# A change to a kernel

A Trainium2 kernel in raw Bass. Each change is traced through the code before it is run; then its result is given, and at the end why.

## The inputs

From the reference program:

~~~python
D_MODEL = 2048
BATCH = 1
SEQ = 512
DEPTH = 1
DEC_BATCH = 8
DEC_SEQ = 4
PAST_LEN = 4096
PAGE_SIZE = 128
MIX_A = D_MODEL // 2
MIX_B = D_MODEL - MIX_A
GDN_HEADS = 8
GDN_DK = MIX_A // GDN_HEADS
GDN_DV = MIX_A // GDN_HEADS
QK_W = GDN_HEADS * GDN_DK
QKV_W = 2 * QK_W + GDN_HEADS * GDN_DV
CONV_W = 4
CHUNK = 64
POOL_WINDOWS = (2, 4, 8, 16)
POOL_GROUPS = len(POOL_WINDOWS)
POOL_CH = MIX_B // POOL_GROUPS
POOL_BUF = max(POOL_WINDOWS) - 1
N_MEM = 256
X_HEADS = 4
X_HEAD_DIM = D_MODEL // X_HEADS
EPS = 1e-6
COL_ZA = QKV_W
COL_A = COL_ZA + GDN_HEADS * GDN_DV
COL_B = COL_A + GDN_HEADS
COL_U = COL_B + GDN_HEADS
COL_ZB = COL_U + MIX_B
IN_COLS = COL_ZB + MIX_B
kernel_name = "hymba_gdn_pool_memxattn_step"
_drawn_inputs = setup_inputs
def setup_inputs(seed: int = 0) -> dict:
    key = jax.random.key(seed)
    ks = jax.random.split(key, 26)
    f32 = jnp.float32
    n_l = DEPTH
    def nrm(k, shape, scale):
        return jax.random.normal(k, shape, f32) * scale
    def gain(k, shape):
        return 1.0 + 0.02 * jax.random.normal(k, shape, f32)
    dt = jnp.exp(jax.random.uniform(ks[11], (n_l, GDN_HEADS), f32, math.log(1e-3), math.log(1e-1)))
    dt_bias = dt + jnp.log(-jnp.expm1(-dt))
    a_log = jnp.log(jax.random.uniform(ks[12], (n_l, GDN_HEADS), f32, 1.0, 16.0))
    return {
        "x_prompt": nrm(ks[0], (BATCH, SEQ, D_MODEL), 1.0),
        "x_sample": nrm(ks[1], (DEC_BATCH, DEC_SEQ, D_MODEL), 1.0),
        "mem_prompt": nrm(ks[2], (BATCH, N_MEM, D_MODEL), 1.0),
        "cache_mem_k": nrm(ks[3], (n_l, DEC_BATCH, N_MEM, X_HEADS, X_HEAD_DIM), 1.0),
        "cache_mem_v": nrm(ks[4], (n_l, DEC_BATCH, N_MEM, X_HEADS, X_HEAD_DIM), 1.0),
        "state_delta": nrm(ks[5], (n_l, DEC_BATCH, GDN_HEADS, GDN_DK, GDN_DV), 0.1),
        "state_conv": nrm(ks[6], (n_l, DEC_BATCH, CONV_W - 1, QKV_W), 1.0),
        "state_pool": nrm(ks[7], (n_l, DEC_BATCH, POOL_BUF, MIX_B), 1.0),
        "norm_mix": gain(ks[8], (n_l, D_MODEL)),
        "w_in": nrm(ks[9], (n_l, D_MODEL, IN_COLS), D_MODEL ** -0.5),
        "conv_w": nrm(ks[10], (n_l, CONV_W, QKV_W), CONV_W ** -0.5),
        "a_log": a_log,
        "dt_bias": dt_bias,
        "gdn_norm": gain(ks[13], (n_l, GDN_DV)),
        "pool_w": nrm(ks[14], (n_l, POOL_GROUPS, POOL_CH, POOL_CH), POOL_CH ** -0.5),
        "pool_scale": gain(ks[15], (n_l, MIX_B)),
        "w_out": nrm(ks[16], (n_l, D_MODEL, D_MODEL), D_MODEL ** -0.5),
        "norm_mem": gain(ks[17], (n_l, D_MODEL)),
        "norm_cross": gain(ks[18], (n_l, D_MODEL)),
        "w_cq": nrm(ks[19], (n_l, D_MODEL, D_MODEL), D_MODEL ** -0.5),
        "w_ck": nrm(ks[20], (n_l, D_MODEL, D_MODEL), D_MODEL ** -0.5),
        "w_cv": nrm(ks[21], (n_l, D_MODEL, D_MODEL), D_MODEL ** -0.5),
        "w_co": nrm(ks[22], (n_l, D_MODEL, D_MODEL), D_MODEL ** -0.5),
        "norm_final": gain(ks[23], (D_MODEL,)),
    }
def setup_inputs(seed=0):
    import zlib
    import numpy as np
    out = dict(_drawn_inputs(seed))
    spreads = {}
    factors = {'gdn_norm': 7.543,
     'pool_scale': 8.0,
     'norm_mem': 2.824,
     'norm_cross': 8.0,
     'norm_final': 2.868}
    for name, (base, spread) in spreads.items():
        noise = np.random.default_rng([zlib.crc32(name.encode()), seed]).standard_normal(out[name].shape)
        drawn = base * np.exp(spread * noise) if base else spread * noise
        out[name] = jnp.asarray(drawn.astype(out[name].dtype))
    for name, factor in factors.items():
        out[name] = (out[name] * factor).astype(out[name].dtype)
    return out
~~~

## The kernel

This version passes the check below. Parts that the changes do not touch are left out, as marked.

~~~python
from contextlib import ExitStack
from dataclasses import dataclass
import numpy as np
import concourse.bass as bass
from concourse import mybir
F32 = mybir.dt.float32
F32R = mybir.dt.float32r
ALU = mybir.AluOpType
ACT = mybir.ActivationFunctionType
AX_X = mybir.AxisListType.X
P = 128
D = 2048
KT = D // P
SEQ = 512
NB, NT = 8, 4
NS = NB * NT
TOK = SEQ + NS
# ... lines 18 to 26 left out
COL_U = COL_A + 2 * HEADS
COL_ZB = COL_U + MIX
WINDOWS = (2, 4, 8, 16)
NG = 4
BUF = 15
EPS = 1e-6
# ... lines 33 to 39 stand in the diff
CSEG = 3 + NT
EXTN = 3 + SEQ + NB * CSEG
YN = EXTN - 3
USEG = BUF + NT
UN = BUF + SEQ + NB * USEG
NTILE = 116
# ... lines 46 to 49 left out
C_SUB = C_UP + T32
C_BLK, C_E16 = C_SUB + P, C_SUB + 2 * P
C_SINCL = C_E16 + BLK
# ... lines 53 to 55 left out
NCONST = C_INV + NG * 16
C_REQ = NCONST
NCONST_ALL = C_REQ + NB * NS
G_MIX, G_MEM, G_CROSS, G_FINAL, G_GDN, G_POOL = 0, 16, 32, 48, 64, 65
NGAIN = 73
NCONV = 4 * NQKV
def constants():
# ... lines 63 to 68 left out
    c[:, C_OWN:C_OWN + T32] = j % T32 // BLK == x // BLK
    c[:, C_UP:C_UP + T32] = (j % T32 < BLK) & (x >= BLK)
    c[:, C_SUB:C_SUB + P] = -1.0 * ((i // BLK == j // BLK) & (i > j))
    c[:, C_BLK:C_BLK + P] = i // BLK == j // BLK
    c[:, C_E16:C_E16 + BLK] = j % BLK == np.arange(BLK)[None, :]
# ... lines 74 to 88 left out
        self.sem, self.left_at = sem, left_at
# ... lines 90 to 94 left out
def build(nc, t):
    with ExitStack() as ctx:
        ARENA, ARENA_END = 16512, 229344
        def sem(name):
            return ctx.enter_context(nc.semaphore(name))
        def put(name, shape, dtype, at):
            return nc.alloc_sbuf_tensor_at(name, [P] + list(shape), dtype, offset=ARENA + 4 * at)
        def area(start, end):
            pos = [start]
            def take(name, shape, dtype=F32):
                n = int(np.prod(shape))
                o = put(name, shape, dtype, pos[0])
                pos[0] += -(-n // 8) * 8
                assert pos[0] <= end, (name, pos[0], end)
                return o
            take.pos = pos
# ... lines 111 to 126 left out
        cst = keep("cst", [NCONST])
# ... lines 128 to 131 left out
        M_W = keep.pos[0]
# ... lines 133 to 135 left out
        ident = cst[:, C_ID:C_ID + P]
        ones = cst[:, C_ONE:C_ONE + P]
        eps_col = cst[:, C_EPS:C_EPS + 1]
        pj = ctx.enter_context(nc.psum_tensor("pj", [P, 4, 512], F32))
        dk = ctx.enter_context(nc.psum_tensor("dk", [P, 4, 512], F32))
# ... lines 141 to 197 left out
        def split_low(dve, stage, j, q):
# ... lines 199 to 204 left out
            dve.tensor_tensor(lo[q][:], w[q][:], high_of(n, q)[:].bitcast(F32), ALU.subtract).then_inc(lo_split, 1)
# ... lines 206 to 235 left out
        take = area(M_W, M_END - 576)
# ... lines 237 to 256 left out
        MEM_PARTS = ((0, 0), (0, 1), (1, 0), (1, 1), (0, 2), (1, 2), (0, 3), (1, 3))
# ... lines 258 to 262 left out
        def x_stats(act, n, src, rows):
# ... lines 264 to 276 left out
            act.activation(stat[0:rows, o + 1:o + 2], stat[0:rows, o:o + 1], ACT.Sqrt, scale=1.0 / D,
# ... lines 278 to 282 left out
        def x_turn(pe, src, drained, slot, part, rows):
            at_least(pe, x_bank, drained)
            for m in range(4):
                k = 4 * part + m
# ... lines 287 to 289 left out
        def x_take_high(act, c, slot, part, dst, lo, rows, g0):
            act.wait_ge(x_turned, c + 1)
            for m in range(4):
                k = 4 * part + m
                a = act.activation(dst[:, k, bass.ds(lo, rows)], dk[:, slot % 3, m * rows:(m + 1) * rows], ACT.Copy,
                                   scale=gain[:, g0 + k:g0 + k + 1])
            a.then_inc(x_high, 1)
        def x_take_low(dve, nhigh, slot, part, hi, dst, lo, rows, g0):
            dve.wait_ge(x_high, nhigh + 1)
            for m in range(4):
                k = 4 * part + m
                a = dve.scalar_tensor_tensor(dst[:, k, bass.ds(lo, rows)], dk[:, slot % 3, m * rows:(m + 1) * rows],
                                             gain[:, g0 + k:g0 + k + 1], hi[:, k, bass.ds(lo, rows)].bitcast(F32),
                                             ALU.mult, ALU.subtract)
# ... lines 304 to 309 left out
        def x_cols_high(act, j, b, rows):
            act.wait_ge(x_scaled, scaled_before(j) + 2 + b)
            for k in range(4 * b, 4 * b + 4):
                a = act.activation(a_hi[:, k, j * P - P:j * P - P + rows], xs_cols[:, k, 0:rows], ACT.Copy,
                                   scale=gain[:, G_MIX + k:G_MIX + k + 1])
            a.then_inc(x_high, 1)
        def x_cols_low(dve, j, b, rows):
# ... lines 317 to 319 left out
            for k in range(4 * b, 4 * b + 4):
                a = dve.scalar_tensor_tensor(a_lo[:, k, at], xs_cols[:, k, 0:rows], gain[:, G_MIX + k:G_MIX + k + 1],
                                             a_hi[:, k, at].bitcast(F32), ALU.mult, ALU.subtract)
            a.then_inc(x_bank, 1)
        def pool_mem(pool):
            for j in range(1, 6):
# ... lines 326 to 329 left out
                for b in range(4):
                    pool.tensor_tensor(xs_cols[:, 4 * b:4 * b + 4, 0:rows], xts[:, 4 * b:4 * b + 4, 0:rows],
                                       rbc[:, 0:rows].unsqueeze(1).to_broadcast([P, 4, rows]), ALU.mult).then_inc(x_scaled, 1)
        def x_block(j):
            return NS if j == 5 else P
        def sp_mem(sp):
            sp.dma_start(xin[0][:], t["mem_prompt"][0, 0:P, :]).then_inc(x_loaded, 16)
            sp.dma_start(cst[:, 0:NFIRST], t["consts"][:, 0:NFIRST]).then_inc(const_loaded, 16)
            for q in range(3):
# ... lines 339 to 341 left out
                if q == 1:
                    sp.dma_start(cst[:, NFIRST:NCONST], t["consts"][:, NFIRST:NCONST]).then_inc(ab_loaded, 16)
# ... lines 344 to 425 left out
        def pe_mem(pe):
# ... lines 427 to 434 left out
            def turn_mem(c):
                def step(pe):
                    block, part = MEM_PARTS[c]
# ... lines 438 to 441 left out
                    x_turn(pe, xin[block], c - 2, c, part, P)
# ... lines 443 to 484 left out
        def take_natural(eng, g, m):
# ... lines 486 to 492 left out
            a = eng.tensor_scalar(o, i, over, None, ALU.mult) if m else eng.activation(o, i, ACT.Copy, scale=over)
            a.then_inc(pj_read, 2)
        def act_mem(act):
# ... lines 496 to 503 left out
            def take_mem(c):
                block, part = MEM_PARTS[c]
                x_take_high(act, c, c, part, hm_hi, block * P, P, G_MEM)
# ... lines 507 to 533 left out
        def dve_mem(dve):
# ... lines 535 to 543 left out
            def take_mem(c):
                block, part = MEM_PARTS[c]
                x_take_low(dve, c, c, part, hm_hi, hm_lo, block * P, P, G_MEM)
# ... lines 547 to 593 left out
        hc = low_area("hc", [4, 5])
        comp = low_area("comp", [CH + 1, BLK])
        xs = low_area("xs", [CH + 1, BLK])
        xt = low_area("xt", [CH + 1, BLK])
        take = area(M_DELTA, M_ROWS)
# ... lines 599 to 607 left out
        u32 = take("u32", [CH, T32])
        uu = take("uu", [CH, P])
        fold = take("fold", [CH, P])
        take("sq_end", [2 * TOK - CH * P])
        t32 = put("t32", [CH, T32], F32, take.pos[0] - 2 * TOK)
        s32 = put("s32", [CH, T32], F32, take.pos[0] - 2 * TOK + CH * T32)
# ... lines 614 to 626 stand in the diff
        sqo_high = put("sqo_high", [TOK], F32R, vbk_at)
        sqo_low = put("sqo_low", [TOK], F32R, vbk_at + TOK)
        sq_split = Reused(x_high, high_before(6))
        take = area(M_B + 10 * TOK, M_B + 16 * TOK)
        s0 = take("s0", [NB, P])
        zraw = take("zraw", [TOK])
# ... lines 633 to 636 left out
        kds = take("kds", [P])
# ... lines 638 to 643 left out
        kd = vbk[:, SEQ:2 * SEQ].rearrange("p (c n) -> p c n", c=CH)
        ds_, dbs, lts, us, ats, rt, tmp, qs_, os_ = (smp[:, i, :] for i in range(9))
        incl = cst[:, C_INCL:C_INCL + P]
        by_block = lambda x: x.rearrange("p (a i) -> p a i", i=BLK)
        S_ = slice(0, NS)
        S2 = slice(0, 2 * NS)
        def per_chunk(x):
            return x.unsqueeze(1).to_broadcast([P, CH, P])
# ... lines 652 to 655 left out
        (qk_silu, vz_silu, sq_done, ssq_done, ln_done, rn_done, d_ready, d_exp, eg_ready, kq_normed, qg_ready,
         dmi_ready, db_ready, kk_done, at_ready, lt_ready, u_ready, kd_ready, v_turned, vb_ready) = (
            sem(n) for n in (
                "qk_silu", "vz_silu", "sq_done", "ssq_done", "ln_done", "rn_done", "d_ready", "d_exp", "eg_ready",
                "kq_normed", "qg_ready", "dmi_ready", "db_ready", "kk_done", "at_ready", "lt_ready",
                "u_ready", "kd_ready", "v_turned", "vb_ready"))
        tt_done, t_next = sem("tt_done"), sem("t_next")
        t0_done, t_ready, ltm_ready, p1_done, p1_ready, tu_done, u_next = (
            sem(n) for n in ("t0_done", "t_ready", "ltm_ready", "p1_done", "p1_ready", "tu_done", "u_next"))
        masked, comp_ready, own_ready, rep_done, sub_step = (
# ... lines 666 to 671 stand in the diff
        (ks_done, r_ready, vn_done, vn_ready, so_done, s_ready, s_stored, ksq_done, qs_ready, rt_step, rt_ready,
         rt_turned, rs_ready, vns_done, vns_ready, vx_ready, os_done, os_ready, s0_scaled, sup_done, s0_new,
         s0_stored) = (sem(n) for n in (
            "ks_done", "r_ready", "vn_done", "vn_ready", "so_done", "s_ready", "s_stored", "ksq_done", "qs_ready",
            "rt_step", "rt_ready", "rt_turned", "rs_ready", "vns_done", "vns_ready", "vx_ready", "os_done", "os_ready",
# ... lines 677 to 683 left out
        take = area(M_W + 4096, M_W + 8192)
# ... lines 685 to 688 left out
        take = area(M_B, M_B + 10 * TOK)
# ... lines 690 to 708 left out
        def pool_rows(pool):
            pool.wait_ge(x_bank, banked_before(6))
            pool.wait_ge(vec_turned, 3)
            pool.memset(comp[:], 0.0)
# ... lines 713 to 726 left out
        def act_rows(act, q):
# ... lines 728 to 732 left out
            if q == 0:
# ... lines 734 to 736 left out
                step(act.activation(head_col[H_, 3:4], head_col[H_, 2:3], ACT.Copy, scale=-1.0))
            if q == 1:
# ... lines 739 to 742 left out
                step(act.activation(r_e[H_, :], r_e[H_, :], ACT.Exp, scale=-1.0))
# ... lines 744 to 750 left out
        def dve_rows(dve, q):
# ... lines 752 to 755 left out
            if q == 0:
                dve.wait_ge(ab_high, 1)
                dve.tensor_tensor(ab[:, :, AB_LOW], ab_f[:], ab[:, :, AB_HIGH].bitcast(F32), ALU.subtract).then_inc(ab_low, 1)
# ... lines 759 to 775 left out
            if q == "sums":
# ... lines 777 to 792 left out
                dve.tensor_tensor(b, a[:, :, P - 1:P].to_broadcast([HEADS, CH, P]), a, ALU.subtract)
                a, b = (r[H_, SEQ:TOK].rearrange("p (c n) -> p c n", c=NB) for r in (r_g, r_egl))
                step(dve.tensor_tensor(b, a[:, :, NT - 1:NT].to_broadcast([HEADS, NB, NT]), a, ALU.subtract))
                assert rd[0] == ROWD_GC
# ... lines 797 to 799 left out
            if q == 3:
                dve.wait_ge(col_turned, 1)
                dve.tensor_copy(cols[:, :, 0:4, :], dk[:, 2, 0:128].rearrange("p (q b h) -> p q b h", q=4, b=4))
                dve.tensor_copy(cols[S_, :, 4, :], dk[S_, 2, 128:160].rearrange("p (q h) -> p q h", q=4)).then_inc(cols_ready, 1)
        rd = [0]
        ROWD_GC = 20
        def pe_cols(pe):
            pe.wait_ge(row_ready, 1)
            for i, r in enumerate((r_g, r_beta, r_egl, r_nb)):
                for b in range(4):
                    pe.transpose(dk[:, 2, i * 32 + b * 8:i * 32 + b * 8 + 8], r[H_, b * P:(b + 1) * P], ident[H_, H_])
                mm = pe.transpose(dk[S_, 2, 128 + i * 8:136 + i * 8], r[H_, SEQ:TOK], ident[H_, H_])
# ... lines 812 to 870 left out
        def act_delta(act, n, q, cast, rows, late_take=lambda: None):
            if q == 3:
# ... lines 873 to 877 left out
                act.activation(vns[NS:2 * NS, :], vns[S_, :], ACT.Copy).then_inc(vns_copied.sem, 1)
            if q == 0:
# ... lines 880 to 897 left out
                act.activation(rn[:, 0:TOK], rn[:, 0:TOK], ACT.Exp, scale=-0.5)
                act.activation(rn[:, TOK:2 * TOK], rn[:, TOK:2 * TOK], ACT.Exp, scale=-0.5,
                               bias=cst[:, C_LNQ:C_LNQ + 1]).then_inc(rn_done, 1)
                act.wait_ge(d_ready, n + 1)
                act.activation(dd[:, 0, 0:SEQ], dd[:, 0, 0:SEQ], ACT.Exp)
                act.activation(ds_[S_, :], ds_[S_, :], ACT.Exp).then_inc(d_exp, 1)
                act.activation(gcb[:], gcb[:], ACT.Exp).then_inc(eg_ready, 1)
            if q == 1:
                cast()
                act.wait_ge(tiles_zero, 1)
                act.wait_ge(lt_ready, n + 1)
                at_least(act, p1_done, NLEV * n)
                for r in range(4):
                    at = slice(r * T32, (r + 1) * T32)
# ... lines 912 to 917 stand in the diff
            if q == 2:
                cast()
                tiles32 = lambda b, m: dk[:, b, 0:CH * m].rearrange("p (c n) -> p c n", c=CH)
                act.wait_ge(p1_done, NLEV * n + 1)
                act.activation(s32[:], tiles32(0, T32), ACT.Copy, scale=-1.0).then_inc(p1_ready, 1)
                late_take()
                act.wait_ge(p1_done, NLEV * n + 2)
                act.activation(s32[:], tiles32(0, T32), ACT.Copy, scale=-1.0).then_inc(p1_ready, 1)
# ... lines 926 to 938 left out
                act.activation(s64[2 * T32:4 * T32, :, :], tiles32(0, 2 * T32)[2 * T32:4 * T32], ACT.Copy, scale=-1.0).then_inc(p1_ready, 1)
                act.wait_ge(tu_done, NLEV * n + 3)
                act.activation(uu[0:2 * T32, :, 2 * T32:4 * T32], tiles32(1, 2 * T32)[0:2 * T32], ACT.Copy).then_inc(u_next, 1)
            if q == 3:
# ... lines 943 to 949 left out
                act.activation(halves(rno), dk[:, 0:2, 0:HALF], ACT.Ln, scale=1.0 / P, bias=eps_col).then_inc(oln_done, 1)
                act.wait_ge(oln_done, n + 1)
                act.activation(rno, rno, ACT.Exp, scale=-0.5).then_inc(rno_ready, 1)
                act.preload_act_table(ACT.Silu)
        CONV_C = 3
        def strip(x, r):
            o, n = (0 if r < 2 else strip_size(r - 2)), strip_size(r)
            return x[:, r % 2, o:o + n].rearrange("p (c j i) -> p c j i", c=CH + 1, j=strip_rows(r))
        def substitute(eng, n):
            for j in range(BLK - 1):
                eng.wait_ge(sub_step, NSUB * n + 2 * j + 1)
                eng.tensor_tensor(xt[:, :, j + 1:BLK], strip(dk, j // 4)[:, :, j % 4, j % 4:],
                                  xs[:, :, j:j + 1].to_broadcast([P, CH + 1, BLK - 1 - j]), ALU.mult).then_inc(sub_step, 1)
                eng.wait_ge(sub_step, NSUB * n + 2 * j + 2)
                eng.tensor_tensor(xs[:, :, j + 1:BLK], xs[:, :, j + 1:BLK], xt[:, :, j + 1:BLK], ALU.add).then_inc(sub_step, 1)
        def start_columns(eng):
            eng.tensor_copy(xs[:], cst[:, C_E16:C_E16 + BLK].unsqueeze(1).to_broadcast([P, CH + 1, BLK])).then_inc(sub_step, 1)
        def dve_delta(dve, n, q, split, conv):
# ... lines 968 to 973 stand in the diff
                dve.wait_ge(sq_done, n + 1)
                dve.wait_ge(sq_split.sem, sq_split.at(4 * n + 1))
                dve.tensor_tensor(sq_low[:], SQ[:], sq_high[:].bitcast(F32), ALU.subtract).then_inc(sq_split.sem, 1)
                split()
                conv()
                at_least(dve, oa_done, n)
                dve.wait_ge(cols_ready, 1)
                dve.tensor_copy(hc[:, :, 0:4], cols[:, :, 0:4, bass.ds(n, 1)].rearrange("p q b o -> p q (b o)"))
                dve.tensor_copy(hc[S_, :, 4:5], cols[S_, :, 4, bass.ds(n, 1)]).then_inc(hc_ready, 1)
# ... lines 983 to 987 left out
                for c in range(CH):
                    dve.tensor_scalar(d_[:, c, :], gcb[:, c * P:(c + 1) * P], hc[:, 0, c:c + 1], 0.0, ALU.subtract, ALU.min)
                dve.tensor_scalar(ds_[S_, :], gcb[S_, SEQ:TOK], hc[S_, 0, 4:5], 0.0, ALU.subtract, ALU.min).then_inc(d_ready, 1)
# ... lines 991 to 993 left out
            if q == 1:
# ... lines 995 to 998 left out
                dve.tensor_tensor(lts[S_, :], dk[S_, 2, 0:NS], dbs[S_, :], ALU.mult).then_inc(lt_ready, 1)
                dve.wait_ge(lt_ready, n + 1)
                dve.tensor_tensor(fold[:], lt[:], per_chunk(cst[:, C_SUB:C_SUB + P]), ALU.mult)
                dve.tensor_tensor(us[S_, :], lts[S_, :], cst[S_, C_SSUB:C_SSUB + NS], ALU.mult).then_inc(masked, 1)
                dve.wait_ge(masked, n + 1)
# ... lines 1004 to 1021 stand in the diff
                substitute(dve, n)
                spread(dve, n)
                dve.wait_ge(v_turned, n + 1)
                dve.tensor_tensor(vb, dk[:, 3, :].rearrange("p (c n) -> p c n", c=CH),
                                  hc[:, 1, 0:4].unsqueeze(2).to_broadcast([P, CH, P]), ALU.mult).then_inc(vb_ready, 1)
# ... lines 1027 to 1034 left out
            if q == 3:
                for c in range(CH):
                    if c > 0:
                        dve.wait_ge(ks_done, 3 * n + c)
                        dve.scalar_tensor_tensor(rr[:], dk[:, 0, 0:P], hc[:, 3, c:c + 1], vb[:, c, :], ALU.mult,
# ... lines 1040 to 1046 left out
                    if c == 2:
                        dve.wait_ge(rt_turned, n + 1)
                        dve.tensor_copy(rs_s[S_, :], dk[S_, 2, P:2 * P]).then_inc(rs_ready, 1)
                    if c == 3:
                        dve.wait_ge(vns_done, n + 1)
                        dve.tensor_copy(vns[S_, :], dk[S_, 0, P:2 * P]).then_inc(vns_ready, 1)
# ... lines 1053 to 1068 left out
                dve.tensor_tensor(sqo_low[:], sqo, sqo_high[:].bitcast(F32), ALU.subtract).then_inc(sq_split.sem, 1)
# ... lines 1070 to 1075 left out
        def spread(dve, n):
            dve.wait_ge(sub_step, NSUB * n + NSUB)
            dve.tensor_tensor(u32[:].rearrange("p c (a i) -> p c a i", i=BLK),
                              xs[:, 0:CH, :].unsqueeze(2).to_broadcast([P, CH, T32 // BLK, BLK]),
                              by_block(cst[:, C_OWN:C_OWN + T32]).unsqueeze(1).to_broadcast([P, CH, T32 // BLK, BLK]), ALU.mult)
            dve.tensor_tensor(by_block(us[S_, :]), xs[S_, CH, :].unsqueeze(1).to_broadcast([NS, NS // BLK, BLK]),
                              by_block(cst[S_, C_BLK:C_BLK + NS]), ALU.mult).then_inc(u_ready, 1)
            dve.wait_ge(u_ready, n + 1)
            dve.transpose(t32[:].rearrange("p c n -> p (c n)"), u32[:].rearrange("p c n -> p (c n)")).then_inc(t0_done, 1)
        def sample_r(dve, n):
# ... lines 1086 to 1091 left out
            dve.tensor_tensor(tmp, vs[:, SEQ:TOK], tmp, ALU.subtract).then_inc(rt_step, 1)
            dve.wait_ge(rt_step, 2 * n + 2)
            dve.tensor_tensor(rt, tmp, betab[:, SEQ:TOK], ALU.mult).then_inc(rt_ready, 1)
        def pool_delta(pool, n, q, old, last=lambda: None):
            if q != 2:
                last()
            if q == 0:
# ... lines 1099 to 1102 left out
                pool.tensor_tensor(dbs[S_, :], ds_[S_, :], betab[S_, SEQ:TOK], ALU.mult).then_inc(db_ready, 1)
                pool.wait_ge(db_ready, n + 1)
                pool.tensor_tensor(d_, d_, per_chunk(incl), ALU.mult)
                pool.tensor_tensor(ds_[S_, :], ds_[S_, :], cst[S_, C_SINCL:C_SINCL + NS], ALU.mult).then_inc(dmi_ready, 1)
# ... lines 1107 to 1116 left out
            if q == 3:
                pool.wait_ge(ksq_done, 2 * n + 1)
                pool.wait_ge(s0_loaded, 16 * n + 16)
                pool.tensor_tensor(s0[:], s0[:], sample3(gcb[:])[:, :, NT - 1:NT].to_broadcast([P, NB, P]),
# ... lines 1121 to 1123 left out
                pool.tensor_tensor(vx[S2, :, :], vns[S2, :].unsqueeze(1).to_broadcast([2 * NS, NB // 2, P]),
                                   cst[S2, C_BM:C_BM + NB // 2].unsqueeze(2).to_broadcast([2 * NS, NB // 2, P]),
# ... lines 1126 to 1128 left out
        def pe_delta(n):
            chunk = lambda x, c: x[:, c * P:(c + 1) * P]
            def norms(pe):
# ... lines 1132 to 1137 left out
                for i in range(4):
                    for part in (sq_high, sq_low):
                        mm = pe.matmul(dk[:, i, 0:HALF], ones_r[:], part[:, i // 2, (i % 2) * HALF:(i % 2 + 1) * HALF],
                                       start=part is sq_high, stop=part is sq_low)
                mm.then_inc(ssq_done, 1)
            def gram(pe):
# ... lines 1144 to 1147 left out
                pe.matmul(dk[S_, 2, 0:2 * NS].rearrange("p (r n) -> p r n", r=2), kq[:, 0, SEQ:TOK], kq[:, 0:2, SEQ:TOK],
                          start=True, stop=True)
                pe.transpose(dk[S_, 2, P:2 * P], kq[:, 0, SEQ:TOK], ident)
                for c in range(CH):
                    mm = pe.transpose(chunk(dk[:, 3], c), chunk(kq[:, 0], c), ident)
                mm.then_inc(kk_done, 1)
            def replicate(pe):
# ... lines 1155 to 1164 stand in the diff
                pe.wait_ge(vz_silu, n + 1)
                for c in range(CH):
                    mm = pe.transpose(chunk(dk[:, 3], c), chunk(vs, c), ident)
                mm.then_inc(v_turned, 1)
            tile32 = lambda x, r, c: x[r * T32:(r + 1) * T32, c, :]
            out32 = lambda b, r, c: dk[r * T32:(r + 1) * T32, b, c * T32:(c + 1) * T32]
# ... lines 1171 to 1222 left out
            def v_new(c):
                def step(pe):
                    if c == 0:
# ... lines 1226 to 1228 left out
                        pe.wait_ge(at_ready, n + 1)
# ... lines 1230 to 1233 left out
            def state_o(c):
                def step(pe):
# ... lines 1236 to 1240 left out
                    pe.matmul(dk[:, 2, 0:P], kd[:, c, :], vn[:], start=True, stop=True)
# ... lines 1242 to 1254 left out
            def sample_pick(pe):
                pe.wait_ge(ks_taken, n + 1)
                for g in range(2):
                    mm = pe.matmul(dk[:, 2, 256 + NS * g:256 + NS * g + NS], ksv[:, g, :], cst[:, C_SEL:C_SEL + NS],
                                   start=True, stop=True)
                mm.then_inc(ksq_done, 1)
            def sample_turn(pe):
                pe.wait_ge(rt_ready, n + 1)
                pe.wait_ge(s_ready, 4 * n + 2)
                pe.transpose(dk[S_, 2, P:2 * P], rt, ident).then_inc(rt_turned, 1)
            def sample_v(pe):
                pe.matmul(dk[S_, 0, P:2 * P], us[S_, :], rs_s[S_, :], start=True, stop=True).then_inc(vns_done, 1)
            def sample_o(pe):
                pe.wait_ge(vns_ready, n + 1)
                pe.wait_ge(s_ready, 4 * n + 4)
                pe.matmul(dk[:, 2, P:P + NS], vns[S_, :], ats[S_, :], start=True, stop=True).then_inc(os_done, 1)
            def sample_s(pe):
                pe.wait_ge(kds_copied.sem, kds_copied.at(n + 1))
                pe.wait_ge(vx_ready, n + 1)
                for r in range(2):
                    half = slice(r * NS, (r + 1) * NS)
                    mm = pe.matmul(dk[:, r, :], kds[half, :], vx[half, :, :].rearrange("p b n -> p (b n)"), start=True, stop=True)
                mm.then_inc(sup_done, 1)
            def o_norm(pe):
                pe.wait_ge(sq_split.sem, sq_split.at(4 * n + 4))
                pe.wait_ge(s0_new, n + 1)
                for b in range(2):
                    for part in (sqo_high, sqo_low):
                        mm = pe.matmul(dk[:, b, 0:HALF], ones_r[:], part[:, b * HALF:(b + 1) * HALF],
                                       start=part is sqo_high, stop=part is sqo_low)
# ... lines 1285 to 1300 left out
        def sp_delta(sp, n, q):
            if q == 0:
# ... lines 1303 to 1305 left out
                for i, o in enumerate((gcb, betab)):
                    sp.dma_start(o[:], row_d[i, bass.ds(n, 1), :].to_broadcast([P, TOK])).then_inc(row_loaded, 16)
# ... lines 1308 to 1366 left out
        def act_rows_all(act, q):
            for part in ((0,), (1,), (), (2,))[q]:
                act_rows(act, part)
        def dve_heads(dve):
            def body(h):
                for q in range(4):
# ... lines 1373 to 1377 left out
                    if is_first(h):
# ... lines 1379 to 1388 left out
                        for part in ((0,), (1,), ("sums",), (3,))[q]:
                            dve_rows(dve, part)
# ... lines 1391 to 1426 left out
        take = area(M_W, M_DELTA)
# ... lines 1428 to 1431 left out
        take = area(M_DELTA, M_HIMIX)
        pw = take("pw", [2, 2, P])
        take = area(M_ROWS, M_END)
# ... lines 1435 to 1446 left out
        take = area(M_DELTA + 2 * 2 * P, M_HIMIX + 6 * TOK)
# ... lines 1448 to 1454 left out
        def keys_in(eng, dst, b, first, loaded, quarters):
            for i in quarters:
                cols = slice(first + i * dst.shape[-1], first + (i + 1) * dst.shape[-1])
                src = t["cache_mem_k"][0, b].rearrange("(g m) h d -> m g (h d)", m=T32)
                eng.dma_start(dst[i * T32:(i + 1) * T32], src[:, :, cols]).then_inc(loaded.sem, 16)
        def keys_out(eng, src, b, tile, step, first, n, stored, quarters):
            for i in quarters:
                dst = keysT_d[b, first * T32:(first + n) * T32, tile + step * i, :].rearrange("(j d) m -> d j m", d=T32)
# ... lines 1463 to 1487 left out
        def sp_pool(sp):
            def body(g):
                first = is_first(g)
                for q in range(4):
                    load_ahead(sp, "pool", g, q)
                    if first:
                        sp_delta(sp, HEADS - 1, q)
                    if q == 0:
                        if first:
# ... lines 1497 to 1500 left out
                        if not first:
# ... lines 1502 to 1505 left out
                    if q == 2 and not first:
# ... lines 1507 to 1509 left out
                    if not first:
                        load_units(sp, 4 * (g - 1) + q, SP_QUARTERS)
                if first:
# ... lines 1513 to 1521 left out
        def act_pool(act):
            def body(g):
                first = is_first(g)
                for q in range(4):
                    if not first:
# ... lines 1527 to 1530 left out
                    if q == 0 and not first:
                        act_ust(act, g - 1, 1)
                    if first:
# ... lines 1534 to 1585 left out
        def mix_take_low(dve, m):
            a, b = MIX_PARTS[m]
            dve.wait_ge(mix_high, m + 1)
            dve.tensor_tensor(mix_lo[:, a:b, :], mixo[:, a:b, :], mix_hi[:, a:b, :].bitcast(F32), ALU.subtract).then_inc(mix_low, 1)
        def dve_windows(dve, g, i):
# ... lines 1591 to 1604 left out
            dve.tensor_tensor(other[:, 0:16], src[:, BUF:BUF + 16], cst[:, C_INV + 16 * g:C_INV + 16 * g + 16], ALU.mult).then_inc(win_step, 1)
            wn[0] += 1
            dve.wait_ge(win_step, wn[0])
            dve.tensor_tensor(dpool[:, i, 0:16], other[:, 0:16], ux[:, BUF:BUF + 16], ALU.subtract)
            dve.scalar_tensor_tensor(dpool[:, i, 16:SEQ], src[:, BUF + 16:BUF + SEQ], iw, ux[:, BUF + 16:BUF + SEQ], ALU.mult, ALU.subtract)
            dve.scalar_tensor_tensor(sample3(dpool[:, i]), u_sample(src)[:, :, BUF:USEG], iw, u_sample(ux[:])[:, :, BUF:USEG],
                                     ALU.mult, ALU.subtract).then_inc(d_tile, 1)
# ... lines 1612 to 1675 left out
        def pe_pool(pe):
            def body(g):
                first = is_first(g)
                steps = delta_steps(HEADS - 1) if first else [{}, {}, {}, {}]
                if not first:
# ... lines 1681 to 1683 left out
                for q in range(4):
                    w = 4 * (16 + g) + q
                    if first and q == 0:
                        pe.wait_ge(st_ready, 24)
                    if not first:
# ... lines 1689 to 1698 left out
        take = area(M_W, M_HIMIX)
# ... lines 1700 to 1709 left out
        assert take.pos[0] + 1536 <= M_HIMIX
        kin_late = put("kin_late", [BLOCKS, P], F32, take.pos[0])
        kout_late = [put("kout_late0", [2, BLOCKS, T32], F32, take.pos[0] + BLOCKS * P),
                     put("kout_late1", [2, BLOCKS, T32], F32, M_C + C_INCL)]
        assert C_INCL + 2 * MEM <= C_INV
# ... lines 1715 to 1764 left out
        def act_out(act):
            def body(j):
                for q in range(4):
# ... lines 1768 to 1775 left out
                    act.activation(a_hi[:, bass.ds(i, 1), :].rearrange("p o n -> p (o n)"), x2[q % 2][:], ACT.Copy,
                                   scale=gain[:, bass.ds(G_CROSS + i, 1)]).then_inc(h_high, 1)
# ... lines 1778 to 1782 left out
        def dve_out(dve):
            def body(j):
                for q in range(4):
# ... lines 1786 to 1802 left out
                    dve.scalar_tensor_tensor(a_lo[:, bass.ds(i, 1), :].rearrange("p o n -> p (o n)"), x2[q % 2][:],
                                             gain[:, bass.ds(G_CROSS + i, 1)],
                                             a_hi[:, bass.ds(i, 1), :].rearrange("p o n -> p (o n)").bitcast(F32),
                                             ALU.mult, ALU.subtract).then_inc(h_low, 1)
# ... lines 1807 to 1852 left out
        assert M_T + 12 * KH * HALF <= M_END - 64 - 2 * NB * NS
# ... lines 1854 to 1923 left out
        def t_make(dve, S, idx):
# ... lines 1925 to 1942 left out
            dve.tensor_tensor(q_t1[:, i, :], q_both[:, 0, second_half], q_both[:, 0, first_half], ALU.subtract)
            dve.tensor_tensor(q_tt[u][:, 1, :], q_both[:, 1, second_half], q_both[:, 0, second_half], ALU.subtract).then_inc(S.t_step.sem, 1)
            dve.wait_ge(S.t_step.sem, S.t_step.at(base + 2))
            dve.tensor_tensor(q_tt[u][:, 0, :], q_both[:, 1, second_half], q_t1[:, i, :], ALU.subtract).then_inc(S.t_step.sem, 1)
            dve.wait_ge(S.t_step.sem, S.t_step.at(base + 3))
            dve.tensor_tensor(q_tt[u][:, 2, :], q_tt[u][:, 0, :], q_both[:, 1, first_half], ALU.subtract).then_inc(S.t_step.sem, 1)
        def t_split(dve, S, idx):
# ... lines 1950 to 1952 left out
            dve.tensor_tensor(q_t[kh][:, :, 1, m, :], q_tt[idx % 2][:], q_t[kh][:, :, 0, m, :].bitcast(F32), ALU.subtract).then_inc(
                S.t_low.sem, 1)
        def t1_split(dve, S, kh):
            rows = slice(kh * KH, (kh + 1) * KH)
            dve.wait_ge(S.t1_high.sem, S.t1_high.at(kh + 1))
            dve.tensor_tensor(a_lo[:, rows, second_half], q_t1[:, rows, :], a_hi[:, rows, second_half].bitcast(F32),
                              ALU.subtract).then_inc(S.t1_low.sem, 1)
        def part_sums(dve, S, G):
# ... lines 1961 to 1964 left out
            for n, (o, a, b, op) in enumerate(((5, 3, 4, ALU.add), (3, 0, 3, ALU.subtract), (1, 5, 0, ALU.subtract),
                                               (6, 2, 1, ALU.subtract))):
# ... lines 1967 to 1969 left out
        def part_to_low(dve, S, G, o):
# ... lines 1971 to 1974 left out
            dve.tensor_tensor(part_low[G % 2][:, o], q_parts[G % 2][:, o], part_high[:, q_slot(n)].bitcast(F32),
                              ALU.subtract).then_inc(S.part_split.sem, 1)
        def combine(dve, S, G, o):
# ... lines 1978 to 1989 left out
            if o == 4:
                dve.wait_ge(S.rest_out.sem, S.rest_out.at(base + 3))
                dve.tensor_tensor(c21, c22, q_bank(o), ALU.subtract).then_inc(S.rest_out.sem, 1)
# ... lines 1993 to 2048 left out
        def act_cq(act):
            for q in range(4):
                if q < 3:
                    cast_high(act, "cq", 0, q + 1)
                if q == 1:
                    act.wait_ge(sums_done, 1)
                    act.activation(col2[:, 0:4], dk[:, 0, 0:4], ACT.Sqrt, scale=1.0 / D, bias=eps_col)
                    act.activation(rsb[:], dk[:, 1, 0:NS], ACT.Sqrt, scale=1.0 / D, bias=eps_col).then_inc(col2_root, 1)
# ... lines 2057 to 2122 left out
        take = area(M_C + C_ONE, M_W)
# ... lines 2124 to 2128 left out
        take = area(M_RAW, M_RAW + 3584)
# ... lines 2130 to 2132 left out
        take = area(M_W + 12288, M_END - 64 - NB * NS)
# ... lines 2134 to 2160 left out
        def load_keys(sp, h, r, first=0, end=4):
            sp.dma_start(key_place[keys_at(h, r)][:, first:end], keysT_d[2 * first + r:2 * end:2, :, DT * h:DT * h + DT, :].rearrange(
# ... lines 2163 to 2186 left out
        mx_done = Reused(at_ready, HEADS)
        nmax = Reused(u_ready, HEADS)
        prb_ready = Reused(kd_ready, HEADS)
# ... lines 2190 to 2211 left out
        def split_product(dve, w):
# ... lines 2213 to 2215 left out
            dve.tensor_tensor(low_co[w % 4][:], raw_co[w % 4][:], high_wide[w % 2][:].bitcast(F32), ALU.subtract).then_inc(lo_split, 1)
# ... lines 2217 to 2246 left out
        def queries(dve, h):
            at_least(dve, sk_done, 2 * h)
            for g in range(4):
                a = dve.tensor_tensor(qm[g][:], qs[:, DT * h:DT * h + DT, :].unsqueeze(1).to_broadcast([P, 2, DT, NS]),
                                      own[:, 2 * g:2 * g + 2, :].unsqueeze(2).to_broadcast([P, 2, DT, NS]), ALU.mult)
            a.then_inc(qm_ready.sem, 1)
        def probabilities(dve, h):
            dve.wait_ge(prt_ready.sem, prt_ready.at(h + 1))
            at_least(dve, svr_turned, h)
            for r in range(2):
                a = dve.tensor_tensor(pmb[:, :, r], prt[:].rearrange("p m g n -> p g m n"),
                                      own[:, r::2, :].unsqueeze(2).to_broadcast([P, 4, 2, NS]), ALU.mult)
# ... lines 2259 to 2323 left out
        def act_exps(act, h):
            act.wait_ge(nmax.sem, nmax.at(h + 1))
            at_least(act, p_turned, h if h < XH - 1 else 0)
            for i in range(4):
                a = act.activation(prbs[h][:, i, :], scp(h)[:, i // 2, (i % 2) * 256:(i % 2) * 256 + 256], ACT.Exp,
                                   scale=col2[:, i:i + 1], bias=m4[:, 4 + i:5 + i], accum_out=m4[:, 8 + i:9 + i])
# ... lines 2330 to 2333 left out
        def dve_turned(dve, h):
            dve.wait_ge(pt_high.sem, pt_high.at(h + 1))
            dve.tensor_tensor(pt_lo[h][:], scp(h), pt_hi[h][:].bitcast(F32), ALU.subtract).then_inc(pt_low.sem, 1)
# ... lines 2337 to 2339 left out
        def dve_turned_values(dve, h):
            dve.wait_ge(vt_high.sem, vt_high.at(h + 1))
            dve.tensor_tensor(vt_lo[h][:], vt_raw[h][:], vt_hi[h][:].bitcast(F32), ALU.subtract).then_inc(vt_low.sem, 1)
# ... lines 2343 to 2383 left out
        def dve_attention(dve):
# ... lines 2385 to 2392 left out
            def over_sums(h):
# ... lines 2394 to 2396 left out
                dve.tensor_tensor(prbs[h][:], prbs[h][:], m4[:, 0:4].unsqueeze(2).to_broadcast([P, 4, MEM]), ALU.mult).then_inc(prb_ready.sem, 1)
            dve.tensor_tensor(qs[:], qx[:, :, SEQ:TOK], rsb[:].unsqueeze(1).to_broadcast([P, KT, NS]), ALU.mult).then_inc(qs_scaled, 1)
# ... lines 2399 to 2446 left out
        def sp_products(sp):
            sp.wait_ge(p_turned.sem, p_turned.at(XH))
            load_half_rows(sp, 0)
            for u in range(24):
# ... lines 2451 to 2456 left out
                if step in (3, 4):
# ... lines 2458 to 2460 left out
                    elif step == 3:
                        sp.dma_start(gain_rows[:], t["norm_final"].rearrange("(o n) -> o n", o=1).to_broadcast([P, D])).then_inc(gain_loaded.sem, 16)
                        sp.dma_start(s_rows[S_, :], x2s_d.rearrange("t k a i -> t (k a i)")).then_inc(xs_loaded.sem, 16)
# ... lines 2464 to 2503 left out
        def dve_product(dve, w, m):
            c, h = divmod(w, XH)
            dve.wait_ge(vw_high.sem, vw_high.at(2 * w + m + 1))
            dve.tensor_tensor(vw_lo[c // 3][h][:, m, :], bank_of(2 * w + m), vw_hi[c // 3][h][:, m, :].bitcast(F32),
                              ALU.subtract).then_inc(vw_low.sem, 1)
# ... lines 2509 to 2629 left out
        def dve_rows_unit(dve, u):
# ... lines 2631 to 2655 left out
            def scale(n, c):
# ... lines 2657 to 2683 left out
        def act_rows_unit(act, u):
# ... lines 2685 to 2692 left out
            def root(n):
                rows = rows_of(n)
                act.wait_ge(row_summed.sem, row_summed.at(TURN[n] + 1))
                act.activation(ssq[rows, n, 5:6], ssq[rows, n, 4:5], ACT.Sqrt, scale=1.0 / D, bias=eps_col[rows, :]).then_inc(row_root.sem, 1)
            def scale(n):
                act.wait_ge(row_over.sem, row_over.at(TURN[n] + 1))
                act.wait_ge(row_gained.sem, row_gained.at(GAINED[n]))
                for c in (0, 1):
                    act.activation(chunk_at(n, c), chunk_at(n, c), ACT.Copy, scale=ssq[rows_of(n), n, 6:7]).then_inc(row_scaled_a.sem, 1)
# ... lines 2702 to 2799 left out
    for i, (name, shape) in enumerate(OUTPUTS):
# ... lines 2801 to 2804 left out
~~~

## The check

Each version is built for the chip and then run in the instruction-level simulator with its race detector on. The run must end, and the outputs must be finite and agree with the reference within bounds. A version can fail by a data race, a semaphore race, a deadlock, NaN or inf, wrong values, a read of memory that it has not written, or a refusal by the build. The simulator fills memory that was never written with NaN and refuses most reads of bytes that still belong to an earlier tile.

## Change 1, to the kernel above

~~~diff
--- before.py
+++ after.py
@@ -33,7 +33,7 @@
 CH = SEQ // P
 LEVELS = 7
 BLK, L0 = 16, 4
-strip_rows = lambda r: min(4, BLK - 1 - 4 * r)
+strip_rows = lambda r: 4
 strip_width = lambda r: BLK - 1 - 4 * r
 strip_size = lambda r: 5 * strip_rows(r) * strip_width(r)
 OWN_BANK = strip_size(0) + strip_size(2)
@@ -614,13 +614,16 @@
         s64 = put("s64", [CH, 2 * T32], F32, take.pos[0] - 2 * TOK + 2 * CH * T32)
         fold_at = take.pos[0] - 2 * TOK
         ksv = put("ksv", [2, P], F32, take.pos[0] - 2 * TOK + 4 * CH * T32)
-        own_row = put("own_row", [2, OWN_BANK], F32, take.pos[0] - 2 * TOK)
-        assert 2 * OWN_BANK <= 2 * TOK
+        strip_at = [2 * sum(strip_size(i) for i in range(r)) for r in range(5)]
+        own_parts = put("own_parts", [strip_at[4]], F32R, take.pos[0] - 2 * TOK)
+        assert strip_at[4] <= 2 * TOK + SEQ
         vbk_at = take.pos[0]
         vbk = take("vbk", [2 * TOK])
         smp = take("smp", [9, NS])
         kqs = take("kqs", [2, NS])
         ones_r = take("ones_r", [P], F32R)
+        blk_r = take("blk_r", [P], F32R)
+        comp_parts = take("comp_parts", [2, CH + 1, BLK], F32R)
         SQ = put("sq", [2, TOK], F32, fold_at)
         sq_high = put("sq_high", [2, TOK], F32R, vbk_at)
         sq_low = put("sq_low", [2, TOK], F32R, fold_at)
@@ -666,6 +669,7 @@
             sem(n) for n in ("masked", "comp_ready", "own_ready", "rep_done", "sub_step"))
         tiles_zero = sem("tiles_zero")
         ks_taken, kqs_ready = sem("ks_taken"), sem("kqs_ready")
+        comp_cast, comp_split = sem("comp_cast"), sem("comp_split")
         kds_copied, vns_copied = Reused(squared, 7), Reused(rooted, 7)
         NLEV = LEVELS - L0
         NSUB = 2 * (BLK - 1) + 1
@@ -912,6 +916,9 @@
                     a = act.activation(lt4[at, :, BLK:T32], lt[at, :, r * T32 + BLK:(r + 1) * T32], ACT.Copy,
                                        scale=cst[at, C_UP + BLK:C_UP + BLK + 1])
                 a.then_inc(ltm_ready, 1)
+                for c in range(CH):
+                    act.activation(kd[:, c, :], dk[:, 3, c * P:(c + 1) * P], ACT.Copy, scale=hc[:, 2, c:c + 1])
+                act.activation(kds[S_, :], dk[S_, 2, P:2 * P], ACT.Copy, scale=hc[S_, 2, 4:5]).then_inc(kd_ready, 1)
                 rows()
                 act.wait_ge(kd_ready, n + 1)
                 act.activation(kds[NS:2 * NS, :], kds[S_, :], ACT.Copy).then_inc(kds_copied.sem, 1)
@@ -968,6 +975,7 @@
             if q == 0:
                 if is_first(n):
                     dve.tensor_copy(ones_r[:], ones)
+                    dve.tensor_copy(blk_r[:], cst[:, C_BLK:C_BLK + P])
                 dve.wait_ge(qk_silu, n + 1)
                 dve.tensor_tensor(SQ[:], kq[:, 0:2], kq[:, 0:2], ALU.mult).then_inc(sq_done, 1)
                 dve.tensor_tensor(sq_high[:], kq[:, 0:2], kq[:, 0:2], ALU.mult).then_inc(sq_split.sem, 1)
@@ -1004,18 +1012,21 @@
                 dve.tensor_reduce(comp[:, 0:CH, :], fold[:].rearrange("p c (a i) -> p c i a", i=BLK), AX_X, ALU.add)
                 dve.tensor_reduce(comp[S_, CH, :], us[S_, :].rearrange("p (a i) -> p i a", i=BLK), AX_X, ALU.add).then_inc(comp_ready, 1)
                 dve.wait_ge(comp_ready, n + 1)
+                dve.tensor_copy(comp_parts[:, 0], comp[:]).then_inc(comp_cast, 1)
+                dve.wait_ge(comp_cast, n + 1)
+                dve.tensor_tensor(comp_parts[:, 1], comp[:], comp_parts[:, 0].bitcast(F32), ALU.subtract).then_inc(comp_split, 1)
+                dve.wait_ge(comp_split, n + 1)
+                both = comp_parts[:].bitcast(F32).rearrange("p h c i -> p (h c) i")
                 for r in range(4):
                     m, w = strip_rows(r), strip_width(r)
-                    a = dve.tensor_tensor(strip(own_row, r), comp[:, :, BLK - w:BLK].unsqueeze(2).to_broadcast([P, CH + 1, m, w]),
-                                          cst[:, C_E16 + 4 * r:C_E16 + 4 * r + m].unsqueeze(1).unsqueeze(3).to_broadcast(
-                                              [P, CH + 1, m, w]), ALU.mult)
+                    shape = [P, 2 * (CH + 1), m, w]
+                    a = dve.tensor_tensor(own_parts[:, strip_at[r]:strip_at[r + 1]].rearrange("p (c j i) -> p c j i", c=2 * (CH + 1), j=m),
+                                          both[:, :, BLK - w:BLK].unsqueeze(2).to_broadcast(shape),
+                                          cst[:, C_E16 + 4 * r:C_E16 + 4 * r + m].unsqueeze(1).unsqueeze(3).to_broadcast(shape), ALU.mult)
                 a.then_inc(own_ready, 1)
                 dve.wait_ge(dmi_ready, n + 1)
                 dve.tensor_tensor(at_[:], kk[:, :, P:2 * P], d_, ALU.mult)
                 dve.tensor_tensor(ats[S_, :], dk[S_, 2, NS:2 * NS], ds_[S_, :], ALU.mult).then_inc(at_ready, 1)
-                dve.tensor_tensor(kd, dk[:, 3, :].rearrange("p (c n) -> p c n", c=CH),
-                                  hc[:, 2, 0:4].unsqueeze(2).to_broadcast([P, CH, P]), ALU.mult)
-                dve.tensor_scalar(kds[S_, :], dk[S_, 2, P:2 * P], hc[S_, 2, 4:5], None, ALU.mult).then_inc(kd_ready, 1)
                 start_columns(dve)
                 split()
                 dve.wait_ge(rep_done, n + 1)
@@ -1155,10 +1166,12 @@
                 pe.wait_ge(own_ready, n + 1)
                 pe.wait_ge(at_ready, n + 1)
                 pe.wait_ge(kd_ready, n + 1)
-                blk = cst[:, C_BLK:C_BLK + P]
-                for b in range(2):
-                    e = strip_size(b) + strip_size(b + 2)
-                    mm = pe.matmul(dk[:, b, 0:e], blk, own_row[:, b, 0:e], start=True, stop=True)
+                for r in range(4):
+                    o, e = (0 if r < 2 else strip_size(r - 2)), strip_size(r)
+                    for part in range(2):
+                        first = strip_at[r] + part * e
+                        mm = pe.matmul(dk[:, r % 2, o:o + e], blk_r[:], own_parts[:, first:first + e],
+                                       start=(part == 0), stop=(part == 1))
                 mm.then_inc(rep_done, 1)
             def turn_v(pe):
                 pe.wait_ge(kd_ready, n + 1)
~~~

### Trace

1. Hunks in order.
- `strip_rows`: now 4 for every r. Touches `strip_size`, `OWN_BANK`, `strip`.
- Allocation: `own_row` becomes `own_parts` (F32R, `strip_at[4]` long, placed at `fold_at`); new `blk_r`, `comp_parts`.
- New semaphores `comp_cast`, `comp_split`.
- `act_delta` q 1: ScalarE writes `kd` from `dk[:, 3]` and `kds` from `dk[S_, 2]`, and increments `kd_ready`.
- `dve_delta` q 0: fills `blk_r` on the first head.
- `dve_delta` q 1: splits `comp` into high and low, writes `own_parts`, loses the `kd`/`kds` writes.
- `replicate`: eight matmuls into banks 0 and 1 of `dk`, two per group.

2. Sizes. `strip_width` is 15, 11, 7, 3, so `strip_size` is 300, 220, 140, 60 (r=3 was 45). `strip_at` is 0, 600, 1040, 1320, 1440. With TOK 544, the assert 1440 <= 1088 + 512 holds. Bank 0 holds 300 + 140 = 440 columns and bank 1 holds 220 + 60 = 280, both within 512. `substitute` ends at j=14, row 2 of strip 3, so the extra row is never read; its mask column `C_E16 + 15` is inside `C_E16`.

3. Where does `own_parts` lie? `fold` plus `sq_end` span 512 + 576 = 1088 words from `fold_at`, and `vbk_at` follows at once. `own_parts` therefore runs 352 words into `vbk[:, 0:352]`. `kd` is `vbk[:, SEQ:2*SEQ]`, words 512 to 1023, so ScalarE's `kd` write does not touch `own_parts`. The definition of `vb` is left out; the assert's `+ SEQ` matches the 512 words below `kd`.

4. Is `vbk[0:352]` ordered? Earlier users include `sq_high` (read by `norms`, finished before `ssq_done`, which precedes `lt_ready` through the norm chain), and the previous head's `vb` and `sqo_high`, which `sq_high` had to follow already. The later writer `dve.tensor_tensor(vb, ...)` follows `dve.wait_ge(rep_done, n + 1)`, so the matmul reads are complete. This overlap is ordered.

5. `fold` is read by the `tensor_reduce` and then overwritten by `own_parts`; `dve.wait_ge(comp_ready, n + 1)` stands between them, as before.

6. Split chain. `comp_cast` and `comp_split` each rise by one per head and are waited at n + 1: head 0 waits for 1, head 3 for 4, head 7 for 8. `comp` rows above NS of slice CH come from `pool.memset(comp[:], 0.0)`. `both` has c = 10, high 0 to 4 and low 5 to 9, so `first = strip_at[r] + part * e` picks the high then the low half. The layout agrees with `strip`. `blk_r` is written at head 0 q 0, and `own_ready` comes later from the same engine after several waits. Space grows by 128 + 160 words; the area end is left out, so no total can be formed.

7. PSUM flags. The Trainium skill, "PSUM — Partial Sum Buffer", states that a first matmul clears the written bits of the whole bank but not the data. Order: r=0 start and add in bank 0 columns 0:300, r=1 in bank 1 0:220, r=2 start in bank 0 300:440, r=3 in bank 1 220:280. When r=2 starts, the r=0 group has finished, since matmuls complete in program order. No open group loses its bits, and the data stays.

8. Is the moved ScalarE block fed? It follows `act.wait_ge(lt_ready, n + 1)`. `lt_ready` comes from a read of `dk[S_, 2, 0:NS]`, which `gram` writes; the VectorE wait on `kk_done` is in lines left out. `hc` is written in q 0 by VectorE before `d_ready`, which ScalarE waits for. The later `act.wait_ge(kd_ready, n + 1)` now covers its own write before the `kds` copy. `replicate` and `turn_v` still wait on `kd_ready`, which still rises once per head. Inputs are in place and no wait cycle forms, since ScalarE reaches `kd_ready` after only `lt_ready` and `p1_done` of the previous head.

9. Who else touches banks 2 and 3 at that time? Bank 3: `turn_v` waits on `kd_ready`, and VectorE reads it only after `v_turned`, so that bank is exclusive. Bank 2 has two readers on partitions 0 to 31:
- ScalarE: `act.activation(kds[S_, :], dk[S_, 2, P:2 * P], ...)`, after `lt_ready`, four `lt4` copies and four `kd` copies.
- VectorE: `dve.tensor_tensor(ats[S_, :], dk[S_, 2, NS:2 * NS], ds_[S_, :], ALU.mult).then_inc(at_ready, 1)`.

10. What orders these two? VectorE's printed waits between `lt_ready` and the `ats` line are `masked`, `comp_ready`, `comp_cast`, `comp_split` (all its own) and `dmi_ready` (GpSimd, derived from q 0's `d_exp`). None derives from `kd_ready` of head n. ScalarE's waits before the `kds` line are `tiles_zero`, `lt_ready`, `p1_done` at `NLEV * n`, and whatever `cast()` waits for; `at_ready` is not among the printed ones. `cast()` stands before `lt_ready` is awaited and handles weights. For head 0 both reads run after `lt_ready` = 1 with no edge between them. Before the change both reads sat in VectorE's own queue, so the change creates the pair.

11. Does read against read count? The same PSUM page of the Trainium skill states that two engines on one bank and quadrant collide, ScalarE read with VectorE read included, and also at disjoint columns. Columns 128:256 and 32:64 are both in bank 2, quadrant 0. This is an unordered same-bank access, present on every head.

12. Operand legality. VectorE writing F32R appears already in `ones_r` and `sq_high`; the new output has three free dimensions, as `strip(own_row, r)` had. The matmul pairs F32R with F32R, with free sizes 300, 220, 140, 60, all even and at even offsets, which explains the `strip_rows` change. ScalarE reads PSUM with a [P, 1] SBUF scale, which is a legal form. One open point: `own_parts` holds bytes that were last written under `fold`, `sq_low` and `vbk`, and it writes all 1440 words before the matmul reads. `vb`, `t32`, `s32` are rewritten afterwards under their own names; the writers of `s64` and `ksv` are partly left out, and the old `own_row` covered 880 words, past the start of `ksv` at 512 but `own_parts` also covers 880 to 1088.

13. Weighing. Sizes, flags, counts and the `vbk` overlap close. The missing order in steps 9 to 11 exists in the semaphore graph on every schedule, from head 0, and it is met before any value could go wrong. The forecast is a reported PSUM bank conflict on `dk` bank 2 between ScalarE's `kds` read and VectorE's `ats` read; a pass remains possible if the detector does not flag two reads.

Verdict before the run: it fails with a data race (chance of passing: 30 in 100).

### Result

The version failed with a data race.

~~~text
PsumBankConflict: PSUM bank conflict (core 0): DVE READ(dk) and the earlier Activation READ(dk) both use PSUM bank 6, partitions 0-31, and nothing orders them: the earlier instruction is Activation instruction #248 and engine DVE is only synchronized with Activation instructions through #235.
Prior Instruction I-1759 : ACT Activation out=[dt.float32@kds_135_set:[[128, 32], [1, 128]]] in=[dt.float32@dk_set+1152:[[2048, 32], [1, 128]], 0, dt.float32@hc_96_set+14:[[20, 32], [1, 1]], 0] func=ActivationFunctionType.Copy  update:S[kd_ready]++1
Current Instruction I-3611 : DVE TensorTensor out=[dt.float32@smp_119_set+128:[[288, 32], [1, 32]]] in=[dt.float32@dk_set+1056:[[2048, 32], [1, 32]], dt.float32@smp_119_set:[[288, 32], [1, 32]]] op=AluOpType.mult  update:S[at_ready]++1
  Fi
~~~

## Trying a fix

Steps 9 to 11 found this. The message's Activation #248 (I-1759) is the `kds` read at `dk` 1152, I-3611 the `ats` read at 1056; bank 6 is `dk` bank 2. Repair: ScalarE waits for `at_ready`, whose remaining producers are printed, unlike `cast()` before `kd_ready`.

~~~diff
--- before.py
+++ after.py
@@ -919,4 +919,5 @@
                 for c in range(CH):
                     act.activation(kd[:, c, :], dk[:, 3, c * P:(c + 1) * P], ACT.Copy, scale=hc[:, 2, c:c + 1])
+                act.wait_ge(at_ready, n + 1)
                 act.activation(kds[S_, :], dk[S_, 2, P:2 * P], ACT.Copy, scale=hc[S_, 2, 4:5]).then_inc(kd_ready, 1)
                 rows()
~~~

`at_ready` rises once per head, on the `ats` read itself, so ScalarE reads bank 2 only afterwards. VectorE reaches that increment through its own counts and `dmi_ready`, none of which needs `kd_ready`, so no cycle forms. VectorE next reads `dk` after `rep_done`, which follows `kd_ready`. Remaining risks are a hidden race in left-out lines and the values of the split F32R product, which this run did not reach; passing is likely. Chance of passing: 84 in 100.

The patched version passed the check.

The pass confirms that the added wait removes the reported conflict, and that the split product stays within the bounds in the simulator; the patched version was not run on a chip. The patch cures the fault and keeps ScalarE's `kd` and `kds` writes. It gives up any overlap of the `kds` read with VectorE's work up to `ats`. That `dmi_ready` needs no `kd_ready` rested partly on left-out lines, so the try was wrong to call the remaining producers of `at_ready` printed.

## Why change 1 failed

The deciding rule is in the message and in the Trainium skill, "PSUM — Partial Sum Buffer": two engines must not touch one bank and quadrant unordered, even for reads of disjoint columns. That page reports status 1004 and wrong read data on trn2, so on a chip the run can end with that status and the reads can return wrong data where the two overlap in time.

Before the change VectorE made both reads, so its own queue kept them apart.

The trace in hindsight. Steps 9 to 11 decided it. Step 8 overstates in saying that ScalarE reaches `kd_ready` after only `lt_ready` and `p1_done`: `act.wait_ge(tiles_zero, 1)` and `cast()` also come first, as step 10 lists.

Step 3 guessed the place of `vb` from the assert. Step 4 relied on the unprinted norm chain, step 8 on an unprinted `kk_done` wait, and step 10 on what `cast()` waits for and on the left-out GpSimd lines between `d_exp` and `dmi_ready`.

The first result settles the doubt of step 13: the detector flags two reads. It also shows that `cast()` supplied no order for this pair. The patched version leaves `own_parts`, `blk_r`, `comp_parts` and the eight matmuls unchanged and passes, so the open points of steps 6 and 12 are no fault in the simulator.

To carry over. When a PSUM access, a read or a write, moves to another engine, list every other engine's access to the same bank and 32-partition quadrant in that window, reads and disjoint columns included. Each pair needs a semaphore chain between them.
